# A change to a kernel

A Trainium2 kernel in raw Bass. Each change is traced through the code before it is run; then its result is given, and at the end why.

## The inputs

From the reference program:

~~~python
D_MODEL = 1024
BATCH = 1
SEQ = 256
DEPTH = 4
N_MIXERS = 3
N_GDN = (DEPTH + 2) // 3
N_SB = (DEPTH + 1) // 3
N_DSA = DEPTH // 3
D_FF = 2816
NORM_EPS = 1e-6
ROPE_THETA = 500000.0
Q_BLOCK = 128
GDN_HEADS = 8
GDN_HEAD_DIM = 128
GDN_DIM = GDN_HEADS * GDN_HEAD_DIM
GDN_CONV = 4
GDN_CHUNK = 64
GDN_IN = 4 * GDN_DIM + 2 * GDN_HEADS
SB_HEADS = 8
SB_HEAD_DIM = 128
SB_DIM = SB_HEADS * SB_HEAD_DIM
DSA_HEADS = 8
DSA_Q_RANK = 384
DSA_KV_RANK = 256
DSA_ROPE_DIM = 32
DSA_NOPE_DIM = 96
DSA_QK_DIM = DSA_ROPE_DIM + DSA_NOPE_DIM
DSA_V_DIM = 128
DSA_IDX_HEADS = 8
DSA_IDX_DIM = 64
DSA_TOPK_MAX = 256
DSA_IN = DSA_Q_RANK + DSA_KV_RANK + DSA_ROPE_DIM + DSA_IDX_DIM + DSA_IDX_HEADS
DEPTH_2 = 2
GLA_HEADS = 4
GLA_DK = 128
GLA_DV = 128
GLA_QK = GLA_HEADS * GLA_DK
GLA_V = GLA_HEADS * GLA_DV
GLA_GATE_RANK = 16
GLA_GATE_NORM = 16.0
GLA_CHUNK = 64
GMLP_GROUPS = 4
GMLP_GROUP_CH = 128
GMLP_WIDTH = GMLP_GROUPS * GMLP_GROUP_CH
GMLP_CHUNK = 128
MOBA_HEADS = 4
MOBA_HD = 128
def setup_inputs(seed=0):
    out = dict(first_inputs(seed))
    for name, value in second_inputs(seed + 1).items():
        if name != "x":
            out[name + "_2"] = value
    return out
def setup_inputs(seed=0):
    import zlib
    import numpy as np
    out = dict(_drawn_inputs(seed))
    spreads = {}
    factors = {'dsa_cq_norm': 3.186,
     'dsa_ckv_norm': 8.0,
     'dsa_kidx_norm': 3.281,
     'b_gate_2': 7.629,
     'gla_norm_w_2': 26.928,
     'gmlp_ln_g_2': 52.31,
     'gmlp_ln_b_2': 50.008,
     'gmlp_b_s_2': 2.996}
    for name, (base, spread) in spreads.items():
        noise = np.random.default_rng([zlib.crc32(name.encode()), seed]).standard_normal(out[name].shape)
        drawn = base * np.exp(spread * noise) if base else spread * noise
        out[name] = jnp.asarray(drawn.astype(out[name].dtype))
    for name, factor in factors.items():
        out[name] = (out[name] * factor).astype(out[name].dtype)
    return out
~~~

## The kernel

This version passes the check below. Parts that the changes do not touch are left out, as marked.

~~~python
from contextlib import ExitStack
import numpy as np
import concourse.bass as bass
from concourse import mybir
ALU = mybir.AluOpType
ACT = mybir.ActivationFunctionType
F32 = mybir.dt.float32
F32R = mybir.dt.float32r
I32 = mybir.dt.int32
AX = mybir.AxisListType.X
P = 128
D = 1024
S = 256
# ... lines 14 to 67 left out
class Queue:
    def __init__(self, name, sem):
        self.name, self.sem, self.ops, self.n, self.seen = name, sem, [], 0, {}
    def wait(self, *tokens):
        need = {}
        def add(t):
            if isinstance(t, list):
                for u in t:
                    add(u)
            elif t is not None and t[1]:
                need[t[0]] = max(need.get(t[0], 0), t[1])
        add(list(tokens))
# ... lines 80 to 108 left out
class Prog:
    def __init__(self, nc, ctx, ten):
# ... lines 111 to 129 left out
        self.xh = self.tensor("xh", [P, 8, S], F32R, at); at += 8192
        self.xl = self.tensor("xl", [P, 8, S], F32R, at); at += 8192
# ... lines 132 to 141 left out
    def restart(self):
# ... lines 143 to 158 left out
        self.lt = [None] * 8
# ... lines 160 to 191 left out
    def late_lt(self):
        return LateTokens(self.lt)
# ... lines 194 to 236 left out
    def _split_piece(self, p):
# ... lines 238 to 243 left out
        a = self.act(lambda e: e.activation(h, r, ACT.Copy), self.land[p], prev)
        b = self.dve(lambda e: e.tensor_tensor(l, r, h.bitcast(F32), ALU.subtract), self.land[p], a)
# ... lines 246 to 273 left out
    def bank(self):
# ... lines 275 to 279 left out
        self.held.add(i)
# ... lines 281 to 312 left out
                            o = o.rearrange("p (a b) -> p a b", a=2)
                        a, c = h_[:, k + j, xs], l_[:, k + j, xs]
                        first, final = k + j == 0, k + j == KT - 1
                        pe.wait(fr if first else None, wt, ltok[k + j] if isinstance(ltok, tuple) else ltok)
                        pe(lambda e, o=o, a=a, r=r1, f=first: e.matmul(o, a, r, start=f, stop=False), inc=False)
                        pe(lambda e, o=o, a=a, r=r2: e.matmul(o, a, r, start=False, stop=False), inc=False)
                        last[t][s] = pe(lambda e, o=o, a=c, r=r1, z=final: e.matmul(o, a, r, start=False, stop=z),
                                        inc=(final or (j == m - 1 and t == 1 and s == half - 1)))
                if (j % 2 or half == 2) and j < m - 1:
                    self.poll()
            self.done(pe.last())
            k += m
            self.poll()
        for t in range(2):
            for s in range(half):
                b, ps, _ = banks[t][s]
                evac(t, s, ps[:, 0:w], last[t][s], b)
    def projB(self, lhs, ltok, W, c0, nt, evac, KT=8):
        pe = self.pe
        h_, l_ = lhs
        i = 0
        late = None
        while i < nt:
            m = min(2, nt - i)
            assert KT * m * P <= PIECE
            v = W[0:KT * P, c0 + i * P:c0 + (i + m) * P].rearrange("(a p) n -> p a n", p=P)
            wh, wl, wt = self.use((KT, m * P), [(None, v)])
            b, ps, fr = self.bank()
            pe.wait(fr, wt)
            for k0 in range(0, KT, 4):
                for q in range(m):
                    o = ps[:, q * S:(q + 1) * S]
                    for k in range(k0, min(KT, k0 + 4)):
                        pe.wait(ltok[k] if isinstance(ltok, tuple) else ltok)
                        a1, a2 = wh[:, k, q * P:(q + 1) * P], wl[:, k, q * P:(q + 1) * P]
                        x1, x2 = h_[:, k, :], l_[:, k, :]
                        f, z = k == 0 and q == 0, k == KT - 1
                        pe(lambda e, o=o, a=a1, r=x1, f=f: e.matmul(o, a, r, start=f, stop=False, skip_group_check=True), inc=False)
                        pe(lambda e, o=o, a=a1, r=x2: e.matmul(o, a, r, start=False, stop=False, skip_group_check=True), inc=False)
                        tk = pe(lambda e, o=o, a=a2, r=x1, z=z: e.matmul(o, a, r, start=False, stop=z, skip_group_check=True), inc=z)
                if k0 + 4 >= KT:
                    self.done(pe.last())
                self.poll()
            if late is not None:
                late()
            late = lambda i=i, m=m, ps=ps, tk=tk, b=b: evac(i, m, ps[:, 0:m * S], tk, b)
            i += m
        late()
    def ac(self, out, in_, func, *tok, scale=1.0, bias=0.0, acc=None):
        return self.act(lambda e: e.activation(out, in_, func, scale=scale, bias=bias, accum_out=acc) if acc is not None
                        else e.activation(out, in_, func, scale=scale, bias=bias), *tok)
    def tt(self, out, a, b, op, *tok, q=None):
        return (q or self.dve)(lambda e: e.tensor_tensor(out, a, b, op), *tok)
    def ts(self, out, a, s1, s2, o0, o1, *tok, q=None):
        if o1 is None:
            return (q or self.dve)(lambda e: e.tensor_scalar(out, a, s1, None, o0), *tok)
        return (q or self.dve)(lambda e: e.tensor_scalar(out, a, s1, s2, o0, o1), *tok)
    def stt(self, out, a, s, b, o0, o1, *tok):
        return self.dve(lambda e: e.scalar_tensor_tensor(out, a, s, b, o0, o1), *tok)
    def cp(self, out, in_, *tok, q=None):
        if q is self.act:
            return self.ac(out, in_, ACT.Copy, *tok)
        return (q or self.dve)(lambda e: e.tensor_copy(out, in_), *tok)
    def mm(self, out, a, b, *tok, start=True, stop=True, inc=True):
        return self.pe(lambda e: e.matmul(out, a, b, start=start, stop=stop), *tok, inc=inc)
    def tr(self, out, a, *tok, inc=True):
        i = self.C(C_ID)
        return self.pe(lambda e: e.transpose(out, a, i), *tok, inc=inc)
    def xT(self, s, src, tok, g, bias=None):
        for k in (4 * s, 4 * s + 2):
            b, ps, fr = self.bank()
            self.pe.wait(fr, tok)
            for j in range(2):
                for t in range(2):
                    tk = self.tr(ps[:, j * S + t * P:j * S + (t + 1) * P], src[:, t, (k + j) * P:(k + j + 1) * P],
                                 inc=(j == 1 and t == 1))
            if bias is None:
                aa = [self.ac(self.xh[:, k + j, :], ps[:, j * S:(j + 1) * S], ACT.Copy, tk, scale=g(k + j)) for j in range(2)]
                for j in range(2):
                    z = self.stt(self.xl[:, k + j, :], ps[:, j * S:(j + 1) * S], g(k + j),
                                 self.xh[:, k + j, :].bitcast(F32), ALU.mult, ALU.subtract, aa[1])
                    self.lt[k + j] = [aa[j], z]
# ... lines 395 to 402 stand in the diff
    def stats(self, s):
        for t in range(2):
            self.sq = self.ac(self.junk[:, :], self.x[:, t, 512 * s:512 * s + 512], ACT.Square, self.xt[t, s],
                              self.act.last(), acc=self.st[:, 2 * s + t:2 * s + t + 1])
    def stats_end(self):
        st = self.st
        z = self.tt(st[:, 4:6], st[:, 0:2], st[:, 2:4], ALU.add, self.sq)
        self.act(lambda e: e.preload_act_table_set(SETX), inc=False)
        a = self.ac(st[:, 6:8], st[:, 4:6], ACT.Ln, z, scale=1.0 / D, bias=self.const[:, C_EPS:C_EPS + 1])
        self.rt = self.ac(st[:, 16:18], st[:, 6:8], ACT.Exp, a, self.dve.last(), scale=-0.5)
    def normed(self, s, gcol):
        self.xT(s, self.x, [self.xt[0, s], self.xt[1, s]], lambda k: self.vec[:, gcol + k:gcol + k + 1])
        self.stats(s)
        if s == 1:
            self.stats_end()
        yield
    def rows_r(self):
        d = self.junk[:, 0:256]
        z = None
        for t in range(2):
            z = self.ts(d[:, t * P:(t + 1) * P], self.C(C_ID), self.st[:, 16 + t:17 + t], None, ALU.mult, None, self.rt, self.sq)
        b, ps, fr = self.bank()
        tk = self.mm(ps[:, 0:256], self.C(C_ONE), d, fr, z)
        a = self.cp(self.rbc[:, :], ps[:, 0:256], tk, self.dve.last(), q=self.act)
        self.free(b, a)
        return a
    def tail(self, lhs, ltok, W, kts, half, nxt, keep=None):
        x = self.x
        for s in range(2):
            def evac(t, _, ps, tk, b, s=s):
                xs = x[:, t, s * 512:(s + 1) * 512]
                if keep is None:
                    z = self.stt(xs, ps, half, xs, ALU.mult, ALU.add, tk, self.xt.get((t, s)))
                else:
                    z = self.stt(xs, xs, keep, ps, ALU.mult, ALU.add, tk, self.xt.get((t, s)))
                self.free(b, z)
                self.xt[t, s] = z
                if nxt == "ln":
                    o = self.st[:, 64 + 12 * t + 6 * s:70 + 12 * t + 6 * s]
                    self.bn = self.dve(lambda e: e.bn_stats(o, xs), z)
            self.projA(lhs, ltok, W, 512 * s, 512, evac, kts=kts)
            if nxt == "rms":
                self.stats(s)
            elif nxt is not None and nxt != "ln":
                self.jobs.append(self.normed(s, nxt))
    def renorm(self, kind, g, b, grow, brow, last=False):
        x, st = self.x, self.st
        rt = [self.load(self.lrow[:, 0, :], grow.partition_broadcast(P), self.pool.last(), self.dve.last())]
        if brow is not None:
            rt.append(self.load(self.lrow[:, 1, :], brow.partition_broadcast(P), self.pool.last()))
        if kind == "rms":
            self.stats_end()
            sc, of, nt = st[:, 16:18], None, self.rt
        else:
            mv = st[:, 88:92].rearrange("p (t m) -> p t m", t=2)
            for t in range(2):
                z = self.dve(lambda e, t=t: e.bn_aggr(mv[:, t, :], st[:, 64 + 12 * t:76 + 12 * t]), self.bn)
            self.act(lambda e: e.preload_act_table_set(SETX), inc=False)
            a = self.ac(st[:, 92:94], mv[:, :, 1], ACT.Ln, z, bias=self.const[:, C_EPS + 1:C_EPS + 2])
            a = self.ac(st[:, 16:18], st[:, 92:94], ACT.Exp, a, scale=-0.5)
            z = self.stt(st[:, 94:96], mv[:, :, 0], -1.0, st[:, 16:18], ALU.mult, ALU.mult, a)
            sc, of, nt = st[:, 16:18], st[:, 94:96], z
        for s in range(2):
            for t in range(2):
                xs = x[:, t, 512 * s:512 * s + 512]
                if t == 0:
                    if of is None:
                        self.xt[t, s] = self.ts(xs, xs, sc[:, 0:1], None, ALU.mult, None, nt)
                    else:
                        self.xt[t, s] = self.ts(xs, xs, sc[:, 0:1], of[:, 0:1], ALU.mult, ALU.add, nt)
                else:
                    self.xt[t, s] = self.ac(xs, xs, ACT.Identity, nt, scale=sc[:, 1:2], bias=0.0 if of is None else of[:, 1:2])
        gf = lambda k: self.vec[:, g + k:g + k + 1]
        bf = None if b is None else (lambda k: self.vec[:, b + k:b + k + 1])
        if last:
            for s in range(2):
                self.rows(s, rt, b)
            return
        self.xT(0, x, [self.xt[0, 0], self.xt[1, 0]], gf, bf)
        self.rows(0, rt, b)
        def rest():
# ... lines 484 to 487 left out
    def rows(self, s, rt, b):
        for t in range(2):
# ... lines 490 to 492 left out
            if b is not None:
                z = self.tt(xs, xs, self.lrow[:, 1, 512 * s:512 * s + 512], ALU.add, z, q=q)
            self.xt[t, s] = z
    def rstd(self, xs, n, epsi, out, junk, *tok):
# ... lines 497 to 500 left out
        a = self.ac(self.st[:, 8:8 + m], ss, ACT.Ln, a, scale=1.0 / n, bias=self.const[:, C_EPS + epsi:C_EPS + epsi + 1])
        return self.ac(out, self.st[:, 8:8 + m], ACT.Exp, a, scale=-0.5)
    def toT(self, srcs, stok, dst_h, dst_l, KT, g=None, k0=0):
        out = []
        for k in range(0, KT, 2):
# ... lines 506 to 513 left out
            if g is None:
                o = dst_h[:, k0 + k:k0 + k + m, :]
                i = ps[:, 0:m * S].rearrange("p (a b) -> p a b", a=m)
                a = self.ac(o, i, ACT.Copy, tk)
                z = self.tt(dst_l[:, k0 + k:k0 + k + m, :], i, o.bitcast(F32), ALU.subtract, a, tk)
            else:
                for j in range(m):
                    a = self.ac(dst_h[:, k0 + k + j, :], ps[:, j * S:(j + 1) * S], ACT.Copy, tk, scale=g(k + j))
                for j in range(m):
                    z = self.stt(dst_l[:, k0 + k + j, :], ps[:, j * S:(j + 1) * S], g(k + j),
                                 dst_h[:, k0 + k + j, :].bitcast(F32), ALU.mult, ALU.subtract, a, tk)
# ... lines 525 to 527 left out
    def ffn(self, wgu, wdn, nxt):
# ... lines 529 to 539 left out
        def flush(keep):
            while len(pend) > keep:
# ... lines 542 to 552 left out
                a = self.ac(o, i, ACT.Copy, tk)
                z = self.tt(hl[:, 2 * c:2 * c + 2, :], i, o.bitcast(F32), ALU.subtract, a, tk)
                self.free(b, z)
                hts[2 * c] = hts[2 * c + 1] = [a, z]
        for c in range(11):
# ... lines 558 to 569 left out
            self.projA((self.xh, self.xl), self.late_lt(), wgu, 0, 512, evac, kts=8, src=src)
# ... lines 571 to 577 left out
    def gdn(self, i, w_in, w_out, nxt):
# ... lines 579 to 593 left out
        lt = self.late_lt()
# ... lines 595 to 601 left out
        X = (self.xh, self.xl)
# ... lines 603 to 607 left out
        self.projB(X, lt, w_in, 3984, 1, evba)
# ... lines 609 to 611 left out
        def gates():
# ... lines 613 to 616 left out
            for t in range(2):
                c = t * P + 112
                self.ts(T1[:, t, :], ps[:, c:c + 8], r[:, t:t + 1], None, ALU.mult, None, tk, self.rt, fe)
                z = self.stt(T2[:, t, :], ps[:, c + 8:c + 16], r[:, t:t + 1], dt, ALU.mult, ALU.add, tk, self.rt)
# ... lines 621 to 624 left out
            z = self.ts(B_, B_, 1.0, None, ALU.add, None, a)
# ... lines 626 to 628 left out
            a = self.ac(T1, T1, ACT.Ln, a, bias=1.0)
            yield
            z = self.stt(G_, T2, 0.0, T1, ALU.max, ALU.add, a)
# ... lines 632 to 643 left out
        def ev(first):
            def f(a0, m, ps, tk, b):
# ... lines 646 to 654 left out
                f_ = [self.ac(ca[:, q, :], ci[:, q, 0:256], ACT.Copy, a, fe, scale=col(0, q)) for q in range(m)]
                for tap in (1, 2, 3):
                    for q in range(m):
                        z = self.stt(ca[:, q, :], ci[:, q, tap:tap + 256], col(tap, q), ca[:, q, :], ALU.mult, ALU.add,
# ... lines 659 to 668 left out
        self.projB(X, lt, w_in, 1024, 8, ev(8))
        self.projB(X, lt, w_in, 0, 8, ev(0))
# ... lines 671 to 682 left out
        def norms():
# ... lines 684 to 689 left out
            def root(v, s1, sq, a):
                b, ps, fr = self.bank()
                tk = self.mm(ps[:, :], C(C_ONE), sq, a, fr)
                a = self.ac(sq, ps[:, :], ACT.Ln, tk, bias=self.const[:, C_EPS:C_EPS + 1])
# ... lines 694 to 720 left out
        def turn_rows():
# ... lines 722 to 731 left out
            for g in (0, 2, 1, 3):
# ... lines 733 to 736 left out
                for h in range(4):
                    z = self.ac(vb[:, t, (h0 + h) * P:(h0 + h + 1) * P], ps[:, h * P:(h + 1) * P], ACT.Copy, tk, fe, gt["b"],
# ... lines 739 to 742 left out
            for g in range(2):
# ... lines 744 to 751 left out
                for h in range(4):
                    z = self.ac(kd[:, (h0 + h) * P:(h0 + h + 1) * P], ps[:, h * P:(h + 1) * P], ACT.Copy, tk, at["keD"][g],
# ... lines 754 to 759 left out
        def prepare(g):
            t, h0 = g // 2, 4 * (g % 2)
            gb, fgb = slot()
            for h in range(4):
                z = self.ac(gb[:, h, :], C(C_ONE), ACT.Copy, gt["g"], fgb, scale=G_[:, t, h0 + h:h0 + h + 1])
# ... lines 765 to 772 left out
            for h in range(4):
                gcol = GC[:, t, h0 + h:h0 + h + 1]
                z1 = self.ts(d1[:, h, :], ps[:, h * P:(h + 1) * P], gcol, 0.0, ALU.subtract, ALU.max, tk, f1, gt["gc"])
            e1 = self.ac(d1[:, :, :], d1[:, :, :], ACT.Exp, z1, scale=-1.0)
            for h in range(4):
                gcol = GC[:, t, h0 + h:h0 + h + 1]
                z2 = self.ts(d2[:, h, :], ps[:, h * P:(h + 1) * P], gcol, 0.0, ALU.subtract, ALU.min, tk, f2)
            e2 = self.ac(d2[:, :, :], d2[:, :, :], ACT.Exp, z2)
            if t == 0:
                for h in range(4):
                    z2 = self.tt(KE[:, 0, h0 + h:h0 + h + 1], ps[:, h * P + 127:h * P + 128], GC[:, 0, h0 + h:h0 + h + 1], ALU.subtract, tk)
                self.free(b, z2)
                at["keD"][g] = self.ac(KE[:, 1, h0:h0 + 4], KE[:, 0, h0:h0 + 4], ACT.Exp, z2)
            else:
                er, f3 = slot()
                ert = self.ac(er[:, :, :], ps[:, :].rearrange("p (a b) -> p a b", a=4), ACT.Exp, tk, f3, z2)
                self.free(b, ert, z2)
# ... lines 790 to 837 left out
        def addto(bpt, base, bt_, op=ALU.add):
            b, ps, tk = bpt
            s, f = slot()
            if op is ALU.add:
                z = self.tt(s[:, :, :], ps, base, ALU.add, tk, bt_, f)
            else:
                z = self.stt(s[:, :, :], ps, -1.0, base, ALU.mult, ALU.add, tk, bt_, f)
# ... lines 845 to 847 left out
        ac = self.act
        def inverse(g):
# ... lines 850 to 854 left out
            rt = self.tt(L[:, :, :], L[:, :, :], D_[:, :, :], ALU.subtract, dtk, bp[2])
            DT, f = slot(); dtt = self.tt(DT[:, :, :], LT[:, :, :], C(C_BDU, 4), ALU.mult, ltt, f)
            give(LT, dtt)
            A, f = slot(); at_ = self.stt(A[:, :, :], D_[:, :, :], -1.0, C(C_ID, 4), ALU.mult, ALU.add, dtk, f)
# ... lines 859 to 863 left out
            b1t = self.tt(B1[:, :, :], D2T[:, :, :], C(C_ID, 4), ALU.add, d2tt, f)
# ... lines 865 to 910 left out
            T_, tt_ = addto(bp, Y2[:, :, :], y2t, op=ALU.subtract)
# ... lines 912 to 927 left out
        def apply(g):
# ... lines 929 to 955 left out
            for h in range(4):
                z1 = self.ac(u[:, h, :], ps[:, h * P:(h + 1) * P], ACT.Copy, tk, gt["be"], scale=BE[:, 1, h0 + h:h0 + h + 1])
            self.free(b, z1)
            vv = vb[:, 1, h0 * P:(h0 + 4) * P]
            z = self.tt(vv, vv, u[:, :, :].rearrange("p a b -> p (a b)"), ALU.subtract, z1)
# ... lines 961 to 983 left out
            a = self.ac(n, SS[:, :, h0:h0 + 4], ACT.Ln, a, scale=1.0 / P, bias=self.const[:, C_EPS:C_EPS + 1])
# ... lines 985 to 1011 left out
        self.projB(X, lt, w_in, 2048, 8, ev(16))
        self.lanes = 4
        zt = []
        def evz(s0):
            def f(t, s, ps, tk, b):
                a = self.ac(zs[:, t, s0 * 512:(s0 + 1) * 512], ps, ACT.Copy, tk, rin, self.rt, scale=r[:, t:t + 1])
# ... lines 1018 to 1020 left out
        for s0 in range(2):
            self.projA(X, lt, w_in, 3072 + 512 * s0, 512, evz(s0), kts=8)
# ... lines 1023 to 1031 left out
    def sba(self, w_in, w_out, nxt):
# ... lines 1033 to 1041 left out
        lt = self.late_lt()
# ... lines 1043 to 1062 left out
        def scores(h):
# ... lines 1064 to 1072 left out
            et[h] = self.ac(l_, e_, ACT.Ln, a, bias=1.0)
        def plus(h):
            z_, e_, l_, m_ = bufs[h % NB]
            d = self.stt(m_, z_, 0.0, l_, ALU.max, ALU.add, et[h])
            self.tt(m_[:, 0:P], m_[:, 0:P], C(C_SU), ALU.mult, d)
            mt[h] = self.tt(m_[:, 256:384], m_[:, 256:384], C(C_SU), ALU.mult, d)
        def sums(h):
# ... lines 1080 to 1085 left out
            d = self.tt(e_, z_, ps[:, 0:384], ALU.subtract, tk)
            self.free(b, d)
            d = self.ts(e_, e_, 0.0, None, ALU.min, None, d)
# ... lines 1089 to 1094 left out
        def values(h):
# ... lines 1096 to 1101 left out
            a = self.ac(oh[:, h, :], ps[:, 0:256], ACT.Copy, tk)
            z = self.tt(ol[:, h, :], ps[:, 0:256], oh[:, h, :].bitcast(F32), ALU.subtract, a, tk)
# ... lines 1104 to 1131 left out
        X = (self.xh, self.xl)
        self.projB(X, lt, w_in, 1024, 8, ev(8))
        self.jobs.append(heads())
        self.projB(X, lt, w_in, 0, 8, ev(0))
        for s0 in range(2):
            def evv(t, s, ps, tk, b, s0=s0):
                z = self.ac(v[:, t, s0 * 512:(s0 + 1) * 512], ps, ACT.Copy, tk, fe, self.rt, scale=r[:, t:t + 1])
                self.free(b, z)
                vt[s0].append(z)
            self.projA(X, lt, w_in, 2048 + 512 * s0, 512, evv, kts=8)
        self.drain()
        self.tail((oh, ol), ht, w_out, 8, 1.0, nxt)
    def attention(self, qT, kT, v, mask, heads, scale, oh, ol, o0, toks, ht):
# ... lines 1145 to 1149 left out
        def scores(h):
# ... lines 1151 to 1156 left out
            z1 = self.stt(s_[:, 0:P], ps[:, 0:P], scale, mask(0), ALU.mult, ALU.add, tk, s_free[h % 4])
            z2 = self.stt(s_[:, P:384], ps[:, P:384], scale, mask(1), ALU.mult, ALU.add, tk)
            self.free(b, z2)
            self.dve(lambda e: e.tensor_reduce(c[:, 0:1], s_[:, 0:P], AX, ALU.max, negate=True), z1)
            z = self.dve(lambda e: e.tensor_reduce(c[:, 1:2], s_[:, P:384], AX, ALU.max, negate=True), z2)
            self.ac(s_[:, 0:P], s_[:, 0:P], ACT.Exp, z, bias=c[:, 0:1], acc=c[:, 2:3])
            et[h] = self.ac(s_[:, P:384], s_[:, P:384], ACT.Exp, z, bias=c[:, 1:2], acc=c[:, 3:4])
        def scale_rows(h):
            s_, c = sb[h % 4], sm[:, 8 * h:8 * h + 8]
            z = self.dve(lambda e: e.reciprocal(c[:, 4:6], c[:, 2:4]), et[h])
            self.ts(s_[:, 0:P], s_[:, 0:P], c[:, 4:5], None, ALU.mult, None, z)
            nt[h] = self.ts(s_[:, P:384], s_[:, P:384], c[:, 5:6], None, ALU.mult, None, z)
# ... lines 1169 to 1178 left out
        def values(h):
# ... lines 1180 to 1184 left out
            a = self.ac(oh[:, o0 + h, :], ps[:, 0:256], ACT.Copy, tk)
            z = self.tt(ol[:, o0 + h, :], ps[:, 0:256], oh[:, o0 + h, :].bitcast(F32), ALU.subtract, a, tk)
# ... lines 1187 to 1199 left out
    def rope(self, v, cos, sin, half, tmp, *tok):
# ... lines 1201 to 1209 left out
        self.tt(x1, t[0], t[1], ALU.subtract, z)
        return self.tt(x2, t[2], t[3], ALU.add, z)
# ... lines 1212 to 1225 left out
    def dsa(self, W, w_uq, w_qidx, w_uk, w_uv, w_out, nxt):
# ... lines 1227 to 1244 left out
        lt = self.late_lt()
# ... lines 1246 to 1249 left out
        def evp(n, c0, w):
            def f(t, s, ps, tk, b):
                o = pj[:, t, c0:c0 + w]
                z = self.ac(o, ps, ACT.Copy, tk, fe, self.rt, scale=r[:, t:t + 1])
# ... lines 1254 to 1260 left out
        def square(n, c0, w, tok):
            for t in range(2):
                a = self.ac(junk[:, 0:w], pj[:, t, c0:c0 + w], ACT.Square, tok, self.act.last(), acc=st[:, 20 + 2 * n + t:21 + 2 * n + t])
            return self.ac(st[:, 28 + 2 * n:30 + 2 * n], st[:, 20 + 2 * n:22 + 2 * n], ACT.Ln, a, scale=1.0 / w, bias=cst[:, C_EPS:C_EPS + 1])
        def normq():
# ... lines 1266 to 1268 left out
            for t in range(2):
                v = pj[:, t, 0:384]
                z = self.ts(v, v, st[:, 36 + t:37 + t], None, ALU.mult, None, a)
# ... lines 1272 to 1274 left out
        def normk():
# ... lines 1276 to 1279 left out
            for t in range(2):
                v = pj[:, t, 384:640]
                zc = self.ts(v, v, st[:, 38 + t:39 + t], None, ALU.mult, None, a)
# ... lines 1283 to 1296 left out
            self.ts(pj[:, 0, 736:744], pj[:, 0, 736:744], float(8 ** -0.5 * 64 ** -0.5), None, ALU.mult, None, pt[1])
            at["w"] = self.ts(pj[:, 1, 736:744], pj[:, 1, 736:744], float(8 ** -0.5 * 64 ** -0.5), None, ALU.mult, None, pt[1])
# ... lines 1299 to 1305 left out
        X = (self.xh, self.xl)
        self.projA(X, lt, W, 0, 384, evp(0, 0, 384), kts=8)
        self.jobs.append(normq())
        self.projA(X, lt, W, 384, 360, evp(1, 384, 360), kts=8)
# ... lines 1310 to 1332 left out
        def turn_q():
            for t in range(2):
                q = ropes[t]
                z2 = self.rope(A4[:, t, :].rearrange("p (h d) -> p h d", h=8), q[:, 0:16], q[:, 16:32], 16, rt_[:, :, :, :], qtk)
                yield
            yield
            at["qT"] = self.headsT(A4, 8, A1, z2, act=True)
            yield
        def index():
            rr = [None, None]
            acc = None
            for h in range(8):
# ... lines 1345 to 1351 left out
                for t, sl in ((0, slice(0, P)), (1, slice(P, 384))):
                    w = pj[:, t, 736 + h:737 + h]
                    if h == 0:
                        z = self.ts(sc[:, sl], rl[j][:, sl], w, None, ALU.mult, None, a, at["w"], fe)
                    else:
                        z = self.stt(sc[:, sl], rl[j][:, sl], w, sc[:, sl], ALU.mult, ALU.add, a, at["w"], acc)
# ... lines 1358 to 1361 left out
            z = self.tt(sc[:, 0:P], sc[:, 0:P], C(C_NEG), ALU.add, acc)
            z = self.tt(sc[:, 256:384], sc[:, 256:384], C(C_NEG), ALU.add, acc, z)
# ... lines 1364 to 1376 left out
            for t, sl in both:
                z[t] = self.ts(wk[:, sl], wk[:, sl], GONE, NEG, ALU.not_equal, ALU.mult, z[t])
                z[t] = self.ts(sc[:, sl], sc[:, sl], NEG * 0.5, NEG, ALU.is_lt, ALU.mult, z[t])
# ... lines 1380 to 1416 left out
    def mixer2(self, l, W, wg, lng, lnb, ws, wb, wo, pos):
# ... lines 1418 to 1424 left out
        lt = self.late_lt()
        X = (self.xh, self.xl)
# ... lines 1427 to 1465 left out
        def angles():
            z = self.cp(pf, pi[:, :], ptk)
            for t in range(2):
                w0, w1 = wi[:, t, 0, :], wi[:, t, 3, :]
                z = a0 = self.ts(w0, cst[:, C_INV:C_INV + 16], pf[:, t:t + 1], None, ALU.mult, None, z)
                for n, off in ((1, 0.0), (0, 0.5)):
                    w2 = wi[:, t, 1 + n, :]
                    z = self.ts(w1, w0, float(np.float32(1 / (2 * np.pi))), 0.5 * off, ALU.mult, ALU.add, a0, z)
                    z = self.ts(w1, w1, 12582912.0, -12582912.0, ALU.add, ALU.add, z)
                    src = w0
                    for part in TWO_PI:
                        z = self.stt(w2, w1, -part, src, ALU.mult, ALU.add, z)
                        src = w2
                    if off:
                        z = self.ts(w2, w2, float(np.float32(np.pi / 2)), None, ALU.add, None, z)
                    z = self.ts(w2, w2, PI_LOW, -PI_LOW, ALU.min, ALU.max, z)
# ... lines 1482 to 1496 left out
        self.projB(X, lt, W, 2048, 1, evl)
        self.projB(X, lt, W, 0, 4, evf(gq))
# ... lines 1499 to 1502 left out
        def decays():
            for h in range(0, 4, 2):
# ... lines 1505 to 1507 left out
                for j in range(2):
                    z = self.ts(tb[:, h + j, :], ps[:, j * S:(j + 1) * S], vec[:, V_BG + 4 * l + h + j:V_BG + 4 * l + h + j + 1], None, ALU.add, None, tk, fe)
# ... lines 1510 to 1513 left out
            a = self.ac(t1[:, :, :], t1[:, :, :], ACT.Ln, a, bias=1.0)
            yield
            z = self.stt(t2[:, :, :], tb[:, :, :], 0.0, t1[:, :, :], ALU.min, ALU.subtract, a, fe)
            yield
            z = self.ts(t2[:, :, :], t2[:, :, :], 1.0 / 16, None, ALU.mult, None, z)
            for h in range(4):
                z1 = self.dve(lambda e, h=h: e.tensor_tensor_scan(tb[:, h, :], cst[:, C_RST:C_RST + 256], t2[:, h, :], 0.0, ALU.mult, ALU.add), z)
# ... lines 1521 to 1523 left out
            for h in range(4):
                for c in range(4):
                    a = self.ac(t1[:, h, 64 * c:64 * c + 64], tb[:, h, 64 * c:64 * c + 64], ACT.Exp, bt, scale=-1.0,
                                bias=tb[:, h, 64 * c + 63:64 * c + 64])
# ... lines 1528 to 1536 left out
        self.projB(X, lt, W, 512, 4, evf(gk))
        msk = [cst[:, C_G64 * P + 63:C_G64 * P + 64], cst[:, C_G64 * P + 127:C_G64 * P + 128]]
        def evv(t, s, ps, tk, b):
            for c in range(2):
                z = self.ts(gv[:, c, t, :], ps, msk[c], None, ALU.mult, None, tk, fe)
            self.free(b, z)
            vt.append(z)
        self.projA(X, lt, W, 1024, 512, evv, kts=8)
        def evg(t, s, ps, tk, b):
            a = self.ac(gg[:, t, :], ps, ACT.Copy, tk, fe)
            self.free(b, a)
            gt.append(a)
        self.projA(X, lt, W, 1536, 512, evg, kts=8)
# ... lines 1550 to 1552 left out
        def gla():
# ... lines 1554 to 1567 left out
            z2 = self.dve(lambda e: e.memset(t2[:, :, :], 0.0), zk)
            for c in range(4):
                d = t1 if c % 2 == 0 else t2
                zq2 = self.cp(v4(d)[:, :, c, :], v4(gq)[:, :, c, :], z1, z2, zq)
# ... lines 1572 to 1584 left out
            for c in range(3):
# ... lines 1586 to 1588 left out
                for h in range(4):
                    if c == 0:
                        z = self.cp(sta[:, h, 0, :], ps[:, h * P:(h + 1) * P], tk, lw)
                    else:
                        z = self.stt(sta[:, h, c, :], sta[:, h, c - 1, :], dec[:, h, c:c + 1], ps[:, h * P:(h + 1) * P], ALU.mult, ALU.add, tk, stt_, at["dec"])
# ... lines 1594 to 1596 left out
            vz = self.tt(gv[:, 0, :, :], gv[:, 0, :, :], gv[:, 1, :, :], ALU.add, tk, vt)
# ... lines 1598 to 1619 left out
            a = self.ac(st[:, 44:52], ss, ACT.Ln, a, scale=1.0 / P, bias=cst[:, C_EPS:C_EPS + 1])
# ... lines 1621 to 1632 left out
        for c, dst in ((0, gu), (1, gz)):
            def evm(t, s, ps, tk, b, dst=dst):
                a = self.ac(dst[:, t, :], ps, ACT.Copy, tk, fe)
                self.free(b, a)
                mt.append(a)
            self.projA(X, lt, W, 2064 + 512 * c, 512, evm, kts=8)
# ... lines 1639 to 1644 left out
        def gmlp():
# ... lines 1646 to 1648 left out
            for t in range(2):
                a = self.ac(junk, y[:, t, :], ACT.Copy, mt, self.act.last(), acc=st[:, 52 + t:53 + t])
            z = self.ts(st[:, 54:56], st[:, 52:54], -1.0 / 512, None, ALU.mult, None, a)
            yield
            for t in range(2):
                z1 = self.ts(y[:, t, :], y[:, t, :], st[:, 54 + t:55 + t], None, ALU.add, None, z, a)
            yield
            for t in range(2):
                a = self.ac(junk, y[:, t, :], ACT.Square, z1, self.act.last(), acc=st[:, 56 + t:57 + t])
            a = self.ac(st[:, 58:60], st[:, 56:58], ACT.Ln, a, scale=1.0 / 512, bias=cst[:, C_EPS + 1:C_EPS + 2])
            a = self.ac(st[:, 60:62], st[:, 58:60], ACT.Exp, a, scale=-0.5)
            yield
            for t in range(2):
                z = self.stt(y[:, t, :], y[:, t, :], st[:, 60 + t:61 + t], rows[:, 0, :], ALU.mult, ALU.mult, a, r1)
            yield
            for t in range(2):
                z = self.tt(y[:, t, :], y[:, t, :], rows[:, 1, :], ALU.add, z, r2)
            b, ps, fr = self.bank()
            for g in range(4):
                tk = self.tr(ps[:, g * P:(g + 1) * P], wS[:, g, :], fr, r3, inc=(g == 3))
            wz = self.tt(wT[:, :, :], ps[:, :].rearrange("p (a b) -> p a b", a=4), C(C_UT, 4), ALU.mult, tk, fe)
            self.free(b, wz)
            yield
            yield
            for t in range(2):
                b, ps, fr = self.bank()
                for g in range(4):
                    tk = self.mm(ps[:, g * P:(g + 1) * P], wT[:, g, :], gz[:, t, g * P:(g + 1) * P], fr, z, wz, inc=(g == 3))
                for g in range(4):
                    u_ = gu[:, t, g * P:(g + 1) * P]
                    zz = self.stt(u_, ps[:, g * P:(g + 1) * P], vec[:, V_BS + 4 * l + g:V_BS + 4 * l + g + 1], u_, ALU.add, ALU.mult, tk, mt)
                self.free(b, zz)
                yield
            yield
            while "gla" not in at:
                yield
            self.act.wait(at["gla"])
            self.dve.wait(at["gla"])
            bl[1].extend(self.toT([gu[:, 0, :], gu[:, 1, :]], zz, brh, brl, 4, k0=4))
            at["gmlp"] = self.now()
            yield
        self.jobs.append(gmlp())
        self.lanes = 2
        tks = []
        for c, dst in ((0, qq), (1, kk), (2, vv)):
            def evo(t, s, ps, tk, b, dst=dst):
                a = self.cp(dst[:, t, :], ps, tk, fe, q=self.act)
                self.free(b, a)
                tks.append(a)
            self.projA(X, lt, W, 3088 + 512 * c, 512, evo, kts=8)
        self.drain()
        self.lanes = 1
        def moba():
            z = []
            for y in (qq, kk):
                for t in range(2):
                    z.append(self.rope(y[:, t, :].rearrange("p (h d) -> p h d", h=4), cs[:, t, 0, :], cs[:, t, 1, :], 16, tmp, tks, sins))
                yield
            g = at["gla"]
            self.act.wait(g)
            self.dve.wait(g)
            self.top = top
            qT = self.alloc("oqT", [P, 4, S])
            kT = self.alloc("okT", [P, 4, S])
            at_ = self.headsT(qq, 4, qT, z)
            yield
            at_ += self.headsT(kk, 4, kT, z)
            yield
            a = self.attention(qT, kT, vv, lambda t: C(C_NEG) if t == 0 else mask1[:, :], 4, float(P) ** -0.5,
                               brh, brl, 8, [*at_, *tks, mk], bl[2])
            for _ in a:
                assert self.top <= top2
                yield
                yield
        self.jobs.append(moba())
        fe = at["gla"] + at["gmlp"]
        self.top = top2
        y = self.alloc("yy", [P, 2, D])
        sg = [self.alloc(f"ysg{j}", [P, 512]) for j in range(4)]
        assert self.top <= top3
        n = [0, 0]
        sr = [None] * 4
# ... lines 1731 to 1736 stand in the diff
            yield
        for br in range(3):
            for s0 in range(2):
                sgt = {}
                def evs(t, s, ps, tk, b):
                    j = n[0] % 4
                    n[0] += 1
                    a = self.ac(sg[j][:, :], ps, ACT.Exp, tk, sr[j], fe, scale=-1.0)
                    self.free(b, a)
                    a = self.ac(sg[j][:, :], sg[j][:, :], ACT.Ln, a, bias=1.0)
                    a = self.ac(sg[j][:, :], sg[j][:, :], ACT.Exp, a, scale=-1.0)
                    sgt[t] = (j, a)
                self.projA(X, lt, W, 4624 + D * br + 512 * s0, 512, evs, kts=8)
                if br == 2 and s0 == 0:
                    self.drain()
                def evy(t, s, ps, tk, b):
                    j, z = sgt[t]
                    ys = y[:, t, 512 * s0:512 * s0 + 512]
                    if br == 0:
                        z = self.tt(ys, ps, sg[j][:, :], ALU.mult, tk, z, fe)
                        self.free(b, z)
                    else:
                        z = self.tt(sg[j][:, :], ps, sg[j][:, :], ALU.mult, tk, z)
                        self.free(b, z)
                        z = self.tt(ys, ys, sg[j][:, :], ALU.add, z, yt[t, s0])
                    sr[j] = z
                    yt[t, s0] = z
                k0 = 4 * br
                self.projA((brh[:, k0:k0 + 4, :], brl[:, k0:k0 + 4, :]), bl[br], wb[br], 512 * s0, 512, evy, kts=4)
                if br == 2:
                    self.jobs.append(turned(s0))
        self.tail((brh, brl), LateTokens(hts), wo, 8, 1.0, "ln", keep=ALPHA)
    def ffn2(self, w1, w2):
        self.soft()
        fe = self.now()
        self.top = self.scr
        x = self.x
        NH = 2
        hh = self.alloc("fhh", [P, 32, S], F32R)
        hl = self.alloc("fhl", [P, 32, S], F32R)
        hb = [self.alloc(f"fhb{i}", [P, 512]) for i in range(NH)]
        lt = self.late_lt()
        rd = [None] * NH
        n = [0]
        pend, hts = [], [None] * 32
        def flush(keep):
            while len(pend) > keep:
                c, toks, slots = pend.pop(0)
                for q in range(2):
                    b, ps, fr = self.bank()
                    self.pe.wait(fr, toks)
                    for j in range(2):
                        for t in range(2):
                            tk = self.tr(ps[:, j * S + t * P:j * S + (t + 1) * P], hb[slots[t]][:, (2 * q + j) * P:(2 * q + j + 1) * P],
                                         inc=(j == 1 and t == 1))
                    i = ps[:, :].rearrange("p (a b) -> p a b", a=2)
                    o = hh[:, 4 * c + 2 * q:4 * c + 2 * q + 2, :]
                    a = self.ac(o, i, ACT.Copy, tk)
                    z = self.tt(hl[:, 4 * c + 2 * q:4 * c + 2 * q + 2, :], i, o.bitcast(F32), ALU.subtract, a, tk)
                    self.free(b, z)
                    hts[4 * c + 2 * q] = hts[4 * c + 2 * q + 1] = [a, z]
                for t in range(2):
                    rd[slots[t]] = tk
        for c in range(8):
            toks, slots = [], []
            def evac(t, s, ps, tk, b):
                if t == 0:
                    flush(0)
                i = n[0] % NH
                n[0] += 1
                a = self.ac(hb[i][:, :], ps, ACT.Relu, tk, rd[i])
                self.free(b, a)
                a = self.ac(hb[i][:, :], hb[i][:, :], ACT.Square, a)
                toks.append(a)
                slots.append(i)
            self.projA((self.xh, self.xl), lt, w1, 512 * c, 512, evac, kts=8)
            pend.append((c, toks, slots))
        def rest():
            flush(0)
            yield
# ... lines 1817 to 1933 left out
~~~

## The check

Each version is built for the chip and then run in the instruction-level simulator with its race detector on. The run must end, and the outputs must be finite and agree with the reference within bounds. A version can fail by a data race, a semaphore race, a deadlock, NaN or inf, wrong values, a read of memory that it has not written, or a refusal by the build. The simulator fills memory that was never written with NaN and refuses most reads of bytes that still belong to an earlier tile.

## Change 1, to the kernel above

~~~diff
--- before.py
+++ after.py
@@ -395,8 +395,8 @@
             else:
                 for j in range(2):
                     y = self.junk[:, j * S:(j + 1) * S]
-                    z = self.ts(y, ps[:, j * S:(j + 1) * S], g(k + j), bias(k + j), ALU.mult, ALU.add, tk, self.lt[(k + j + 6) % 8] if k + j >= 2 else None)
-                    a = self.ac(self.xh[:, k + j, :], y, ACT.Copy, z)
+                    a = self.ac(self.xh[:, k + j, :], ps[:, j * S:(j + 1) * S], ACT.Identity, tk, scale=g(k + j), bias=bias(k + j))
+                    z = self.ts(y, ps[:, j * S:(j + 1) * S], g(k + j), bias(k + j), ALU.mult, ALU.add, tk, a, self.lt[(k + j + 6) % 8] if k + j >= 2 else None)
                     z2 = self.tt(self.xl[:, k + j, :], y, self.xh[:, k + j, :].bitcast(F32), ALU.subtract, a)
                     self.lt[k + j] = [a, z2]
             self.free(b, z)
@@ -1731,6 +1731,7 @@
         yt = {}
         hts = [None] * 8
         def turned(s0):
+            yield
             t = self.toT([y[:, 0, 512 * s0:512 * s0 + 512], y[:, 1, 512 * s0:512 * s0 + 512]], [yt[0, s0], yt[1, s0]],
                          brh, brl, 4, k0=4 * s0)
             hts[4 * s0:4 * s0 + 4] = [t] * 4
~~~

### Trace

1. Inventory.
   - Hunk 1, `xT` with a bias: the write of `self.xh[:, k + j, :]` on ACT now reads the PSUM bank `ps` directly, with `ACT.Identity`, a scale and a bias. It used to read `y` in `junk`. The DVE `ts` that writes `y` now comes second and waits for `tk`, `a` and the older `lt`. The subtraction into `xl` is unchanged and still carries only `a`.
   - Hunk 2, `turned(s0)`: one `yield` before `toT`. It shifts when `brh`/`brl` columns `4*s0..4*s0+3` and `hts` are filled.

2. Operand legality of the new activation. ACT may read PSUM, and the output is an SBUF f32r tile, as in the branch without bias. Scale and bias are `[P,1]` columns of `vec`, from `gf` and `bf`. `ACT.Identity` with a pointer scale and a pointer bias already stands in `renorm`. The operands are legal.

3. The PSUM bank. Do ACT and DVE read one bank together? For k=0, j=0: `a0` reads columns 0..255 after `tk`, and `z0` waits for `tk, a`. For j=1: `a1` reads columns 256..511 after `tk`, with no wait for `z0`, which reads columns 0..255 of that same bank. A possible overlap ACT-read against DVE-read therefore exists: `a1` can run while `z0` runs. The Trainium skill's PSUM page says that any two engines on one bank and quadrant at once collide, reads included. The old code had only DVE reads here. Whether the checker flags two reads is not shown; this is a possible fault on hardware.

4. Freeing the bank. `self.free(b, z)` takes `z` of j=1. That `z` waits for `a1`, and ACT's FIFO puts `a0` before it. The next owner of the bank therefore follows all four reads; that is what the added `a` buys.

5. `xh` overwritten too early? `a` waits for `tk`, a PE completion. Earlier matmuls that read `xh` precede those transposes in PE order, and they had waited for the earlier `lt` tokens, which cover the DVE readers of `xh`. This is ordered.

6. `y` written and read. Order on the DVE queue for j=0:
   - `z0 = ts(y, ps, ..., tk, a, lt...)` writes `junk[:, 0:256]`.
   - `z2 = tt(xl, y, xh, SUBTRACT, a)` reads `junk[:, 0:256]`.

   Does anything make `z2` wait for `z0` to complete? In the old version `a` was an ACT copy that waited for `z`, so a wait for `a` implied `z` complete. Now `a` depends on `tk` only and completes before `z0` even begins. `z2`'s one token, `a`, was already met by `z0`, so it adds nothing. The two instructions are adjacent on DVE with no completion wait for the write of `y`.

7. Does the engine order them anyway? The Trainium skill's VectorE page states that the pipeline flush does not make a same-engine read-after-write safe, and that the tail of a tile just written is read stale. Could the queue class insert the wait itself? The body of its call is in lines left out. The printed code passes the producer's token to DVE consumers throughout: `d = self.stt(m_, ...)` then `self.tt(m_..., d)`; `self.ts(e_, e_, 0.0, ..., d)`; each step of `angles` passes `z`. The printed lines rest on explicit tokens.

8. Other trips. At k=0, j=1 the same pair runs on `junk[:, 256:512]`. At k=2, j=0, `z` waits for `lt[(2+0+6)%8] = lt[0]`, holding `z2` of k=0, so the reuse of the half is ordered, but the new `z2` again lacks `z`. At k=6, j=1 the index is 12%8 = 4+... correction: (6+1+6)%8 = 5, which is `lt[5]`, the right predecessor. Every trip repeats the unguarded read.

9. Hunk 2. Does the late `toT` see the right values? `s0` is a generator parameter, and `yt` is filled by branch 2's `evy` before `turned(s0)` is appended. For s0=0, a whole `projA` pass of polls follows. For s0=1, `tail` needs `hts[4]` at k=4. `projA` polls on odd j inside a piece and after each piece, so at least two polls come before k=4 for pieces of 2 or 4 rows: the first meets the new `yield`, the second runs `toT`. `LateTokens` and the job runner are left out, so a larger delay cannot be judged. `turned(0)` is past its work by then. Nothing printed fails here.

10. Weighing. The unordered `y` write and read on DVE occurs in every biased `xT` call, on every schedule. The ACT/DVE same-bank read of step 3 belongs to the same class. The values might come out right in the simulator, but its race detector should report the missing wait. The forecast is a data race on `junk`.

Verdict before the run: it fails with a data race (chance of passing: 7 in 100).

### Result

The version failed with a data race.

~~~text
PsumBankConflict: PSUM bank conflict (core 0): DVE READ(ps2) and the earlier Activation READ(ps2) both use PSUM bank 2, partitions 0-31, and nothing orders them: the earlier instruction is Activation instruction #1498 and engine DVE is only synchronized with Activation instructions through #1497.
Prior Instruction I-25302 : ACT Activation out=[dt.float32r@xh_8_57_set+256:[[2048, 128], [1, 256]]] in=[dt.float32@ps2_set+256:[[512, 128], [1, 256]], dt.float32@vec_1_50_set+330:[[385, 128], [1, 1]], dt.float32@vec_1_50_set+314:[[385, 128], [1, 1]], 0] func=ActivationFunctionType.Identity  update:S[s_act]++1
Current Instruction I-21371 : DVE TensorScalarPtr wait:S[s_act]>=1497 out=[dt.float32@junkp_4_53_set:[[512, 128], [1, 256]]] in=[dt.float32@ps2_set:[[512, 128], [1, 256]], dt.float32@vec_1_50_set+313:[[385, 128], [1, 1]], dt.float32@vec_1_50_set+329:[[385, 128], [1, 1]]] op0=AluOpType.mult reverse0=False op1=AluOpType.add reverse1=False apply_transpose=False is_tensor_scalar_addr=False is_scalar_tensor_tensor=False is_tensor_tensor_scan=False negate_second_output=False  update:S[s_dve]++1
~~~

## Trying a fix

Step 3 found this fault. DVE's `z` for j=0 reads `ps2` columns 0..255 while Activation #1498, the j=1 `Identity`, reads columns 256..511; DVE waits only for 1497. A repair must put both ACT reads before either DVE read, and close step 6's unguarded `junk` read too.

~~~diff
--- before.py
+++ after.py
@@ -394,10 +394,10 @@
                     self.lt[k + j] = [aa[j], z]
             else:
+                aa = [self.ac(self.xh[:, k + j, :], ps[:, j * S:(j + 1) * S], ACT.Identity, tk, scale=g(k + j), bias=bias(k + j)) for j in range(2)]
                 for j in range(2):
                     y = self.junk[:, j * S:(j + 1) * S]
-                    a = self.ac(self.xh[:, k + j, :], ps[:, j * S:(j + 1) * S], ACT.Identity, tk, scale=g(k + j), bias=bias(k + j))
-                    z = self.ts(y, ps[:, j * S:(j + 1) * S], g(k + j), bias(k + j), ALU.mult, ALU.add, tk, a, self.lt[(k + j + 6) % 8] if k + j >= 2 else None)
-                    z2 = self.tt(self.xl[:, k + j, :], y, self.xh[:, k + j, :].bitcast(F32), ALU.subtract, a)
-                    self.lt[k + j] = [a, z2]
+                    z = self.ts(y, ps[:, j * S:(j + 1) * S], g(k + j), bias(k + j), ALU.mult, ALU.add, tk, aa[1], self.lt[(k + j + 6) % 8] if k + j >= 2 else None)
+                    z2 = self.tt(self.xl[:, k + j, :], y, self.xh[:, k + j, :].bitcast(F32), ALU.subtract, aa[j], z)
+                    self.lt[k + j] = [aa[j], z2]
             self.free(b, z)
     def stats(self, s):
~~~

Both `Identity` reads are issued first and both `ts` reads wait for `aa[1]`, so the two engines no longer share the bank unordered. The token `z` orders the write of `y` before the subtraction. `free` still follows the last bank read, and no buffer is added. What could remain is hunk 2: the late `toT` meets `hts[4]` only if the left-out job runner advances at every poll, which two polls would satisfy. Chance of passing: 84 in 100.

The patched version passed the check.

The run bears out the ordering of the bank's reads; the patched version was not run on a chip. The patch cures the fault and keeps both hunks. The sentence before the patch, that a repair must put both ACT reads before either DVE read, was too strict: an order in either direction between each ACT read and each DVE read of the bank would do, for instance the j=1 activation waiting for the j=0 `ts`. It gives up the overlap of the j=0 `ts` with the j=1 activation, the pair that conflicted. The `z` added to the subtraction and hunk 2's `yield` were not tested alone. The forecast's condition on polls is a guess about the left-out job runner; the pass shows the `yield` harmless in this run.

## Why change 1 failed

The rule that decides the case is the one that the checker states, and the Trainium skill's PSUM page agrees: two engines on one bank and quadrant must be ordered, reads against reads and disjoint columns included. Before the change only DVE read the bank in this branch after the transposes, since the ACT copy read `y`.

A chip could be harmed too: by that page, overlapping reads raise `PSUM_COLLISION` and mostly return wrong data.

The trace in hindsight. The forecast of a data race was right, but its chief cause was not the reported one. Step 3 found the pair and left it as "a possible fault on hardware". The result settles its doubt: the checker does flag two reads.

Step 10 is wrong in "The forecast is a data race on `junk`": the report is a conflict over a PSUM bank.

The missing token of steps 6 to 8 was real in the printed lines, and the patched version passes `z` there. No run shows whether the checker would report it alone. Step 7 rested partly on the unseen body of the queue's call. Step 9 rested partly on the unseen `LateTokens` and job runner; the patched version keeps the added `yield`, which settles it for the simulator only.

To carry over. When a read of a PSUM bank moves from one engine to another, list every access to that bank per loop trip and check that each pair on two engines in one quadrant is ordered, reads and disjoint columns included. When the moved instruction had also carried a wait between two DVE instructions, check that their read-after-write still has a token.
